# A change to a kernel

A Trainium2 kernel in raw Bass. Each change is traced through the code before it is run; then its result is given, and at the end why.

## The inputs

From the reference program:

~~~python
D_MODEL = 1024
BATCH = 1
SEQ = 512
DEPTH = 2
PLE_DIM = 256
HEAD_DIM = 64
DA_HEADS = 4
DA_V = 2 * HEAD_DIM
DA_QK = DA_HEADS * 2 * HEAD_DIM
DA_WIDTH = DA_HEADS * DA_V
MLA_HEADS = 8
MLA_NOPE = 64
MLA_ROPE = 32
MLA_V = 64
MLA_Q_RANK = 256
MLA_KV_RANK = 128
MLA_WIDTH = MLA_HEADS * MLA_V
SW_HEADS = 8
SW_KV_HEADS = 2
SW_GROUP = SW_HEADS // SW_KV_HEADS
SW_WINDOW = 128
SW_WIDTH = SW_HEADS * HEAD_DIM
N_BRANCHES = 3
REL_BUCKETS = 32
REL_MAX_DIST = 128
BIAS_HEADS = DA_HEADS + SW_HEADS
Q_BLOCK = 128
ROPE_THETA = 10000.0
EPS = 1e-6
NEG = -1e30
IN_SIZES = (DA_QK, DA_QK, DA_WIDTH, DA_WIDTH,
            MLA_Q_RANK, MLA_KV_RANK, MLA_ROPE, MLA_WIDTH,
            SW_HEADS * HEAD_DIM, SW_KV_HEADS * HEAD_DIM, SW_KV_HEADS * HEAD_DIM, SW_WIDTH,
            N_BRANCHES * D_MODEL)
IN_TOTAL = sum(IN_SIZES)
N_A_LAYERS = DEPTH // 2
N_B_LAYERS = DEPTH - N_A_LAYERS
RMS_EPS = 1e-6
RET_HEADS = D_MODEL // 256
RET_QK_DIM = D_MODEL // RET_HEADS
RET_CHUNK = 128
def setup_inputs(seed=0):
    out = dict(first_inputs(seed))
    for name, value in second_inputs(seed + 1).items():
        if name != "x":
            out[name + "_2"] = value
    return out
def setup_inputs(seed=0):
    import zlib
    import numpy as np
    out = dict(_drawn_inputs(seed))
    spreads = {}
    factors = {'mla_q_norm': 3.226,
     'sw_sinks': 3.552,
     'ret_gn_gain_2': 4.827,
     'kv_norm_2': 5.278,
     'norm_mix_post_2': 4.051,
     'norm_ffn_pre_2': 3.164,
     'norm_ffn_post_2': 4.727,
     'ffn_conv_b_2': 4.657}
    for name, (base, spread) in spreads.items():
        noise = np.random.default_rng([zlib.crc32(name.encode()), seed]).standard_normal(out[name].shape)
        drawn = base * np.exp(spread * noise) if base else spread * noise
        out[name] = __import__('jax').numpy.asarray(drawn.astype(out[name].dtype))
    for name, factor in factors.items():
        out[name] = (out[name] * factor).astype(out[name].dtype)
    return out
~~~

## The kernel

This version passes the check below. Parts that the changes do not touch are left out, as marked.

~~~python
import math
from contextlib import ExitStack, contextmanager
import numpy as np
import concourse.bass as bass
from concourse import mybir
F32 = mybir.dt.float32
F32R = mybir.dt.float32r
I32 = mybir.dt.int32
ALU = mybir.AluOpType
ACT = mybir.ActivationFunctionType
P = 128
SEQ = 512
# ... lines 13 to 27 left out
RING = 2
SLOT = 12
LBANKS = 4
# ... lines 31 to 48 left out
STREAM = []
for _l in range(DEPTH):
    STREAM += [(f"lat{_l}", 7, 8), (f"da{_l}", 16, 8), (f"mla{_l}", 8, 8), (f"sw{_l}", 8, 8),
               (f"gate{_l}", 24, 12), (f"wout{_l}", 8, 8), (f"ple{_l}", 8, 10)]
STREAM += [("ret", 48, 8), ("retout", 16, 8), ("up0", 44, 8), ("down0", 16, FH),
           ("dil", 72, 8), ("wo", 8, 8), ("up1", 44, 8), ("down1", 16, FH)]
WIDTH = [w for _, n, w in STREAM for _ in range(n)]
SEMAPHORES = (
    "loaded", "x_loaded", "scratch", "spread", "biased", "raw0", "raw1",
    "hi_done", "lo_done", "chunk_done",
# ... lines 59 to 61 left out
    "operand",
# ... lines 63 to 75 stand in the diff
    STAGES += [f"{_s}{_l}" for _s in ("mix", "ple")]
STAGES += ["ret", "ffn0", "dil", "ffn1", "end"]
N_STAGES = len(STAGES)
STAGE = {n: i for i, n in enumerate(STAGES)}
class Tally:
# ... lines 81 to 85 left out
    def up(self, name, n=1):
        self.k[name] = self.k.get(name, 0) + n
    def add(self, name, n):
        self.up(name, n)
        return n
    def one(self, name):
        return self.add(name, 1)
    def at(self, name, plus=0):
        value = self.base.get(name, 0) + self.k.get(name, 0) + plus
        assert not isinstance(value, int) or value > 0, (name, value)
        return value
# ... lines 97 to 103 left out
        before, c0 = dict(self.k), self.c
# ... lines 105 to 128 left out
def constants():
# ... lines 130 to 150 left out
    ret = (1.0 / (10000.0 ** np.linspace(0.0, 1.0, P, dtype=np.float64))).astype(f)
# ... lines 152 to 169 left out
def two_stacks_kernel(nc, d, out):
    scratch = nc.dram_tensor("bias_vectors", (2, BHEADS, RV), F32, kind="Internal").ap()
    copies = nc.dram_tensor("bias_copies", (BHEADS, P, RV), F32, kind="Internal").ap()
    with ExitStack() as ctx:
        sems = {n: ctx.enter_context(nc.semaphore(n)) for n in SEMAPHORES}
# ... lines 175 to 180 left out
        RAW = [sb(f"w_raw{s}", [P, SLOT * P]) for s in range(RING)]
        WH = [sb(f"w_hi{s}", [P, SLOT * P], F32R) for s in range(RING)]
        WL = [sb(f"w_lo{s}", [P, SLOT * P], F32R) for s in range(RING)]
# ... lines 184 to 190 left out
        TA = sb("ta", [P, SEQ])
        TB = sb("tb", [P, SEQ])
# ... lines 193 to 197 left out
        def at(name, shape, offset, dt=F32):
            size = int(np.prod(shape[1:])) * 4
            assert offset + size <= arena_bytes, (name, offset + size, arena_bytes)
            return nc.alloc_sbuf_tensor_at(name, shape, dt, offset=base + offset)
# ... lines 202 to 264 left out
        DQ = [at(f"dil_q{n}", [P, 3, SEQ], (24 + 9 * n) * T1) for n in range(2)]
        DK = [at(f"dil_k{n}", [P, 3, SEQ], (27 + 9 * n) * T1) for n in range(2)]
# ... lines 267 to 285 left out
        def _(sp):
# ... lines 287 to 294 left out
            def load(w, width, i):
                slot = t.c % RING
# ... lines 297 to 299 left out
                sp.dma_start(RAW[slot][:, 0:width * P], src).then_inc(sems[f"raw{slot}"], t.add(f"raw{slot}", 16))
                t.c += 1
            for name, n, width in STREAM:
# ... lines 303 to 310 left out
            for k in range(KT):
                t.up("x_ready")
                sp.wait_ge(sems["x_ready"], t.at("x_ready"))
                sp.dma_start(out[:, k, :], X[:, k, :]).then_inc(sems["stored"], t.add("stored", 16))
            sp.wait_ge(sems["stored"], t.at("stored"))
        @block.gpsimd
        def _(pool):
            t = Tally(pool)
            def after(stage):
                pool.wait_ge(sems["stage_pe"], stage)
                pool.wait_ge(sems["stage_act"], stage)
# ... lines 322 to 327 stand in the diff
                pool.dma_start(copies[h], scratch[0 if h < 4 else 1, h:h + 1, :].to_broadcast([P, RV])).then_inc(sems["spread"], t.add("spread", 16))
# ... lines 329 to 331 left out
            for h in range(4):
                pool.dma_start(BDA[:, h, :], window(h, P - 1, SEQ)).then_inc(sems["biased"], t.add("biased", 16))
            for h in range(8):
# ... lines 335 to 349 stand in the diff
            fetch(DS[:], d["dil_angles"][:, 1, :])
            fetch(DM[0][:], d["masks"][:, 1, SEQ - 2 * P:SEQ])
# ... lines 352 to 357 stand in the diff
                e.attention(kind, l)
# ... lines 359 to 369 left out
        def run(e):
# ... lines 371 to 381 left out
            for l in range(DEPTH):
                stage(f"mix{l}", mix, e, l)
                stage(f"ple{l}", e.ple, l)
# ... lines 385 to 397 left out
        UNITS = [(i, m) for i in range(QT) for m in range(2)]
# ... lines 399 to 401 left out
        def _(pe):
            t = Tally(pe)
            class Programs:
# ... lines 405 to 424 left out
                def products(self, bank, tile, width, hi, lo, k, start, stop):
                    slot = t.c % RING
# ... lines 427 to 432 left out
                    pe.wait_ge(sems["lo_done"], t.at("lo_done", CREDITS["lo_done"]))
                def finish(self, ins):
                    ins.then_inc(sems["chunk_done"], t.one("chunk_done"))
# ... lines 436 to 438 left out
                    pe.wait_ge(sems["evicted"], t.at("evicted", LBANKS - of))
# ... lines 440 to 467 left out
                    ins.then_inc(sems["v_turned"], t.one("v_turned"))
# ... lines 469 to 477 left out
                    pe.wait_ge(sems["evicted"], t.at("evicted", LBANKS))
# ... lines 479 to 481 left out
                def attention(self, kind, l):
# ... lines 483 to 487 left out
                        pe.wait_ge(sems["scored"], t.at("scored"))
# ... lines 489 to 496 left out
                    def t_unit(u, i):
                        _, n = key_blocks(kind, i)
# ... lines 499 to 501 left out
                        pe.wait_ge(sems["pt_copied"], t.at("pt_copied"))
# ... lines 503 to 508 left out
                        pe.wait_ge(sems["pt_copied"], t.at("pt_copied", CREDITS["pt_copied"] - ahead))
# ... lines 510 to 516 left out
                        ins.then_inc(sems["pv_done"], t.one("pv_done"))
# ... lines 518 to 539 left out
                            pe.wait_ge(sems["evicted"], t.at("evicted", LBANKS))
                        else:
                            pe.wait_ge(sems["evicted"], t.at("evicted", LBANKS - 1))
# ... lines 543 to 546 left out
                            pe.wait_ge(sems["evicted"], t.at("evicted", LBANKS - ahead))
# ... lines 548 to 552 left out
                        pe.wait_ge(sems["v_token"], t.at("v_token"))
# ... lines 554 to 556 left out
                            pe.wait_ge(sems["sum_used"], t.at("sum_used", CREDITS["sum_used"]))
# ... lines 558 to 572 left out
                                    pe.wait_ge(sems["evicted"], t.at("evicted", LBANKS - 1))
# ... lines 574 to 577 left out
                                        pe.wait_ge(sems["sum_used"], t.at("sum_used"))
# ... lines 579 to 585 left out
                                    pe.wait_ge(sems["v_token"], t.at("v_token"))
                                    pe.wait_ge(sems["o_used"], t.at("o_used"))
# ... lines 588 to 590 left out
                            pe.wait_ge(sems["evicted"], t.at("evicted", LBANKS))
# ... lines 592 to 598 left out
                                    pe.wait_ge(sems["evicted"], t.at("evicted", LBANKS - (kind == "sw")))
# ... lines 600 to 606 left out
                                        pe.wait_ge(sems["v_token"], t.at("v_token"))
                                    pe.wait_ge(sems["o_used"], t.at("o_used"))
# ... lines 609 to 651 left out
                def ple(self, l):
# ... lines 653 to 687 left out
                            pe.wait_ge(sems["evicted"], t.at("evicted", LBANKS - later))
                            if j:
                                pe.wait_ge(sems["v_token"], t.at("v_token"))
# ... lines 691 to 697 left out
                        pe.wait_ge(sems["rotated"], t.at("rotated"))
# ... lines 699 to 711 left out
                        pe.wait_ge(sems["v_token"], t.at("v_token"))
# ... lines 713 to 715 left out
                                pe.wait_ge(sems["y_copied"], t.at("y_copied", -2))
# ... lines 717 to 721 left out
                        pe.wait_ge(sems["y_copied"], t.at("y_copied"))
# ... lines 723 to 730 left out
                def dilated(self):
# ... lines 732 to 747 left out
                                pe.wait_ge(sems["v_token"], t.at("v_token"))
                            else:
                                pe.wait_ge(sems["rotated"], t.at("rotated"))
                            pe.matmul(banks[DAUX][:], PERM[:], (TA, TB)[x % 3][:], start=True, stop=True).then_inc(sems["swapped"], t.one("swapped"))
                            t.up("rotated")
                        else:
                            pe.wait_ge(sems["evicted"], t.at("evicted", LBANKS - begun))
                            pe.wait_ge(sems["rotated"], t.at("rotated"))
# ... lines 756 to 761 left out
                        pe.wait_ge(sems["scored"], t.at("scored", CREDITS["scored"] - 1))
# ... lines 763 to 767 left out
                    def t_group(u, g):
                        i, m = UNITS[u]
                        at_ = sum(key_blocks("sw" if f == 0 else "da", i)[1] for f in range(g)) * P
                        t.up("pt_copied")
                        pe.wait_ge(sems["pt_copied"], t.at("pt_copied"))
# ... lines 773 to 777 left out
                        pe.wait_ge(sems["pt_copied"], t.at("pt_copied", CREDITS["pt_copied"]))
                        if u == 0:
                            t.up("o_used")
                            pe.wait_ge(sems["o_used"], t.at("o_used"))
# ... lines 782 to 787 left out
                        ins.then_inc(sems["pv_done"], t.one("pv_done"))
# ... lines 789 to 808 left out
                            pe.wait_ge(sems["rotated"], t.at("rotated"))
# ... lines 810 to 818 left out
                    pe.wait_ge(sems["rotated"], t.at("rotated"))
# ... lines 820 to 828 left out
        def _(act):
            t = Tally(act)
            def hi_part():
                if t.c >= len(WIDTH):
                    return
                slot, n = t.c % RING, WIDTH[t.c] * P
# ... lines 835 to 838 left out
                act.copy(WH[slot][:, 0:n], RAW[slot][:, 0:n]).then_inc(sems["hi_done"], t.one("hi_done"))
# ... lines 840 to 847 left out
            class Programs:
# ... lines 849 to 857 left out
                    act.sem_inc(sems["pt_copied"], 1)
# ... lines 859 to 886 left out
                    act.wait_ge(sems["v_turned"], t.at("v_turned"))
                    act.copy(dst, banks[bank][:].rearrange("p (b k) -> p b k", b=QT)).then_inc(sems["v_token"], t.one("v_token"))
# ... lines 889 to 901 left out
                def attention(self, kind, l):
                    def e_unit(u, m):
                        _, n = key_blocks(kind, UNITS[u][0])
                        t.up("scored")
                        act.wait_ge(sems["scored"], t.at("scored", CREDITS["scored"]))
# ... lines 907 to 909 left out
                    def c_unit(n_unit, i):
                        _, n = key_blocks(kind, i)
# ... lines 912 to 914 left out
                        act.wait_ge(sems["pv_done"], t.at("pv_done"))
                        act.copy(PT[n_unit % 2][:, 0:n * P], banks[TURN][:, 0:n * P]).then_inc(sems["pt_copied"], t.one("pt_copied"))
                    def silu():
                        t.up("z_ready")
                        act.wait_ge(sems["z_ready"], t.at("z_ready"))
                        act.activation(TC[:], (NZ if kind == "mla" else TC)[:], ACT.Silu).then_inc(sems["gate"], t.one("gate"))
# ... lines 921 to 941 left out
                            act.wait_ge(sems["pv_done"], t.at("pv_done", CREDITS["pv_done"]))
                            act.wait_ge(sems["o_used"], t.at("o_used", CREDITS["o_used"]))
# ... lines 944 to 958 left out
                                act.wait_ge(sems["pv_done"], t.at("pv_done", CREDITS["pv_done"] - 1))
                                self.v_out(VT[:], VBANK)
                    t.turns(4, body)
                def gates(self, l):
                    def body(it):
                        for j in range(6):
                            hi_part()
                            t.up("gate_in")
                            act.wait_ge(sems["gate_in"], t.at("gate_in"))
                            T_ = (TA, TB)[j % 2]
                            act.activation(T_[:], T_[:], ACT.Sigmoid).then_inc(sems["gate"], t.one("gate"))
                    t.turns(4, body)
                def linear(self, parts, hi, lo, m, g, src=None):
                    if src is not None:
                        t.up("o_used", KT)
                        for k in range(KT):
                            if k == KT - 1:
                                act.wait_ge(sems["o_used"], t.at("o_used", CREDITS["o_used"]))
# ... lines 977 to 985 left out
                def ple(self, l):
# ... lines 987 to 991 left out
                    def body(it):
                        for j in range(2):
# ... lines 994 to 999 stand in the diff
                    t.turns(4, body)
                def ffn_up(self, l):
                    self.postnorm(M2)
                    self.prenorm([(HH, HL, f"ffnpre{l}")], SQ2, True)
                    def body(it):
                        for j in range(2):
# ... lines 1006 to 1009 left out
                            t.up("gate_in")
                            act.wait_ge(sems["gate_in"], t.at("gate_in"))
                            act.activation(GL[j][:], CO[j][:], ACT.Gelu_apprx_tanh).then_inc(sems["gate"], t.one("gate"))
# ... lines 1013 to 1028 left out
                            act.copy(RY[:, e, :], banks[TURN + e % 2][:]).then_inc(sems["y_copied"], t.one("y_copied"))
# ... lines 1030 to 1033 left out
                            act.wait_ge(sems["centred"], t.at("centred"))
# ... lines 1035 to 1040 left out
                            act.wait_ge(sems["gate_in"], t.at("gate_in"))
                            act.activation(RP[:, e, :], RP[:, e, :], ACT.Silu).then_inc(sems["gate"], t.one("gate"))
                    t.turns(RET_HEADS, body)
                def dilated(self):
                    def e_unit(u):
                        t.up("scored")
                        act.wait_ge(sems["scored"], t.at("scored", CREDITS["scored"]))
                        w = dil_width(UNITS[u][0])
                        act.activation(DP[u % 2][:, 0:w], DP[u % 2][:, 0:w], ACT.Exp, bias=sm(NM + u), accum_out=sm(DEN + u)).then_inc(sems["exped"], t.one("exped"))
                    def c_unit(u):
                        i, m = UNITS[u]
                        for g in range(3):
                            _, n = key_blocks("sw" if g == 0 else "da", i)
# ... lines 1054 to 1090 left out
            run(e)
# ... lines 1092 to 1105 stand in the diff
                dve.sem_inc(sems[name], 1)
                t.up(name)
            def chunk():
                t.up("chunk_done")
                dve.wait_ge(sems["chunk_done"], t.at("chunk_done", CREDITS["chunk_done"]))
            def split(hi, lo, src):
                dve.tensor_copy(hi, src).then_inc(sems["dve_step"], t.one("dve_step"))
                dve.wait_ge(sems["dve_step"], t.at("dve_step"))
                dve.tensor_tensor(lo, src, hi.bitcast(F32), ALU.subtract).then_inc(sems["dve_step"], t.one("dve_step"))
                dve.wait_ge(sems["dve_step"], t.at("dve_step"))
            def rstd(bank, n, dst=RSTD):
                t.up("summed")
                dve.wait_ge(sems["summed"], t.at("summed"))
                dve.tensor_scalar(VAR[:], banks[bank][:], 1.0 / n, EPS, ALU.mult, ALU.add).then_inc(sems["var_ready"], t.one("var_ready"))
# ... lines 1120 to 1123 left out
            class Programs:
# ... lines 1125 to 1128 left out
                    dve.wait_ge(sems["stage_dve"], t.at("stage_dve"))
# ... lines 1130 to 1136 stand in the diff
                    t.up("loaded", 144)
# ... lines 1138 to 1146 left out
                    dve.tensor_scalar(TC[:], TC[:], MAGIC, None, ALU.add).then_inc(sems["dve_step"], t.one("dve_step"))
                    dve.wait_ge(sems["dve_step"], t.at("dve_step"))
                    dve.tensor_scalar(TC[:], TC[:], -MAGIC, None, ALU.add).then_inc(sems["dve_step"], t.one("dve_step"))
                    dve.wait_ge(sems["dve_step"], t.at("dve_step"))
                    for part in (TWO_PI_A, TWO_PI_B, TWO_PI_C):
                        dve.scalar_tensor_tensor(ANG[:], TC[:], -part, ANG[:], ALU.mult, ALU.add).then_inc(sems["dve_step"], t.one("dve_step"))
                        dve.wait_ge(sems["dve_step"], t.at("dve_step"))
                    dve.tensor_scalar(TB[:], ANG[:], math.pi / 2, None, ALU.add).then_inc(sems["dve_step"], t.one("dve_step"))
# ... lines 1155 to 1157 left out
                    dve.tensor_tensor(TB[:], TB[:], TC[:], ALU.add).then_inc(sems["dve_step"], t.one("dve_step"))
# ... lines 1159 to 1166 left out
                    for l in range(DEPTH):
                        for a in range(2):
                            ins = dve.tensor_tensor_reduce(TC[:, 0:HEAD], LAM[:, l, 2 * a, :], LAM[:, l, 2 * a + 1, :], 1.0, 0.0,
                                                           ALU.mult, ALU.add, sm(MX + 2 * l + a))
# ... lines 1171 to 1177 left out
                    for l in range(DEPTH):
                        dve.tensor_tensor(sm(LAMC + l), sm(DEN + 2 * l + 1), sm(DEN + 2 * l), ALU.subtract).then_inc(sems["dve_step"], t.one("dve_step"))
                        dve.wait_ge(sems["dve_step"], t.at("dve_step"))
                        dve.tensor_scalar(sm(LAMC + l), sm(LAMC + l), -LAM_INIT[l], None, ALU.add).then_inc(sems["dve_step"], t.one("dve_step"))
# ... lines 1182 to 1186 left out
                    for n, dst in enumerate((RVF, RVW)):
                        dve.tensor_copy(dst[:, 0:RV // 2], banks[2 * n][0:BHEADS, 0:RV // 2]).then_inc(sems["dve_step"], t.one("dve_step"))
# ... lines 1189 to 1195 stand in the diff
                    if g is None:
                        ins = dve.tensor_tensor(lo[:, k, :], X[:, k, :], hi[:, k, :].bitcast(F32), ALU.subtract)
                    else:
                        ins = dve.scalar_tensor_tensor(lo[:, k, :], X[:, k, :], gain(g, k), hi[:, k, :].bitcast(F32), ALU.mult, ALU.subtract)
# ... lines 1200 to 1204 left out
                def postnorm(self, m, target=None):
                    rstd(OUTB, D)
                    for k in range(KT + 3):
                        if k < KT:
                            dve.tensor_tensor(m[:, k, :], m[:, k, :], RSTD[:], ALU.mult).then_inc(sems["dve_step"], t.one("dve_step"))
                        if 0 < k <= KT:
                            dve.wait_ge(sems["dve_step"], t.at("dve_step", -1 if k < KT else 0))
                            dve.tensor_tensor(X[:, k - 1, :], X[:, k - 1, :], m[:, k - 1, :], ALU.add).then_inc(sems["x_ready"], t.one("x_ready"))
# ... lines 1213 to 1215 left out
                def latents(self, l):
# ... lines 1217 to 1220 left out
                    def latent(bank, n, k, name, hi, lo):
                        rstd(bank, n * P, RSTD2)
                        for a in range(n):
                            dve.scalar_tensor_tensor(TC[:], LQ[:, k + a, :], gain(name, a), RSTD2[:], ALU.mult, ALU.mult).then_inc(sems["dve_step"], t.one("dve_step"))
# ... lines 1225 to 1231 stand in the diff
                        dve.tensor_tensor(dst, banks[j % LBANKS][:], RSTD[:], ALU.mult).then_inc(sems["evicted"], t.one("evicted"))
                        dve.wait_ge(sems["evicted"], t.at("evicted", CREDITS["evicted"]))
# ... lines 1234 to 1239 left out
                    t.up("v_turned")
# ... lines 1241 to 1244 left out
                    dve.tensor_tensor(KR[:], TA[:], TB[:], ALU.add).then_inc(sems["dve_step"], t.one("dve_step"))
# ... lines 1246 to 1251 left out
                def attention(self, kind, l):
                    scale = float((HEAD + ROPE) ** -0.5) if kind == "mla" else float(HEAD ** -0.5)
                    branch = ("da", "mla", "sw").index(kind)
                    def u1(u):
                        i, m = UNITS[u]
                        _, n = key_blocks(kind, i)
# ... lines 1258 to 1315 left out
                    def mla_evict(n):
# ... lines 1317 to 1328 left out
                        elif n == 4:
                            part()
                            dve.scalar_tensor_tensor(TA[:], banks[0][:], scale, SIN[:], ALU.mult, ALU.mult).then_inc(sems["evicted"], t.one("evicted"))
                            dve.wait_ge(sems["evicted"], t.at("evicted", CREDITS["evicted"]))
                            dve.tensor_tensor(AR[:], AR[:], TA[:], ALU.add).then_inc(sems["dve_step"], t.one("dve_step"))
# ... lines 1334 to 1337 left out
                    def gate_tile():
                        if kind != "mla":
                            chunk()
                            evict(TC[:], 3 if kind == "da" else 1)
                        signal("z_ready")
# ... lines 1343 to 1351 left out
                    t.up("v_turned", 0 if kind == "sw" else 4)
                    biases(0)
# ... lines 1354 to 1371 stand in the diff
                    first_units()
                    gate_tile()
                    def body(it):
                        more = not isinstance(it, int) or it < 3
                        if kind == "da":
                            for i in range(QT):
# ... lines 1378 to 1385 stand in the diff
                                if more and i == 2:
# ... lines 1387 to 1393 left out
                            t.up("pv_done", QT)
                        else:
# ... lines 1396 to 1409 stand in the diff
                                    chunk()
                                    evict(AQ[:], 0, scale)
                                    biases(it + 1)
                                elif kind == "mla":
                                    if u == 2:
                                        dve.wait_ge(sems["gate"], t.at("gate", 1))
                                    for n in {2: (0, 1), 5: (2, 3, 4, 5)}.get(u, ()):
                                        mla_evict(n)
                            t.up("pv_done", len(UNITS))
                        t.up("gate")
                        dve.wait_ge(sems["gate"], t.at("gate"))
                        dve.wait_ge(sems["pv_done"], t.at("pv_done", CREDITS["pv_done"]))
                        dve.tensor_tensor(TB[:], banks[OUTB][:], TC[:], ALU.mult).then_inc(sems["o_used"], t.one("o_used"))
                        dve.wait_ge(sems["o_used"], t.at("o_used", CREDITS["o_used"]))
                        if more:
                            gate_tile()
                        if kind == "da":
                            rstd(3, P, RSTD2)
                            signal("sum_used")
# ... lines 1429 to 1433 left out
                    if kind == "sw":
                        signal("made")
                def gates(self, l):
# ... lines 1437 to 1443 stand in the diff
                            dve.wait_ge(sems["gate"], t.at("gate"))
                            if b == 0:
                                dve.tensor_tensor(TC[:], T_[:], banks[g + 1][:], ALU.mult).then_inc(sems["evicted"], t.one("evicted"))
                                dve.wait_ge(sems["evicted"], t.at("evicted", CREDITS["evicted"]))
                            else:
                                dve.tensor_tensor(T_[:], T_[:], banks[g + 1][:], ALU.mult).then_inc(sems["evicted"], t.one("evicted"))
                                dve.wait_ge(sems["evicted"], t.at("evicted", CREDITS["evicted"]))
                                dve.tensor_tensor(TC[:], TC[:], T_[:], ALU.add).then_inc(sems["dve_step"], t.one("dve_step"))
# ... lines 1452 to 1457 left out
                def linear(self, parts, hi, lo, m, g, src=None):
                    if src is not None:
                        for k in range(KT):
                            t.up("operand_hi")
                            dve.wait_ge(sems["operand_hi"], t.at("operand_hi"))
                            dve.tensor_tensor(lo[:, k, :], src[:, k, :], hi[:, k, :].bitcast(F32), ALU.subtract).then_inc(sems["operand"], t.one("operand"))
                    dve.memset(TC[:], 0.0).then_inc(sems["dve_step"], t.one("dve_step"))
                    dve.wait_ge(sems["dve_step"], t.at("dve_step"))
# ... lines 1466 to 1472 stand in the diff
                                              G[:, bass.ds(GAINS[g] + 2 * it + j, 1)], None, ALU.mult).then_inc(sems["evicted"], t.one("evicted"))
                            dve.wait_ge(sems["evicted"], t.at("evicted", CREDITS["evicted"]))
# ... lines 1475 to 1477 left out
                            dve.tensor_tensor(TC[:], TC[:], (TA, TB)[j][:], ALU.add).then_inc(sems["dve_step"], t.one("dve_step"))
                            dve.wait_ge(sems["dve_step"], t.at("dve_step"))
                    t.turns(4, body)
                def ple(self, l):
# ... lines 1482 to 1484 left out
                    for k in range(2):
                        dve.tensor_copy(PH[:, k, :], PX[:, k, :]).then_inc(sems["dve_step"], t.one("dve_step"))
                        dve.wait_ge(sems["dve_step"], t.at("dve_step"))
                        dve.tensor_tensor(PL[:, k, :], PX[:, k, :], PH[:, k, :].bitcast(F32), ALU.subtract).then_inc(sems["operand"], t.one("operand"))
# ... lines 1489 to 1495 stand in the diff
                            T_ = (TA, TB)[j]
# ... lines 1497 to 1504 stand in the diff
                    for n in range(2):
                        dve.memset(GE[n][:, 0:2], 0.0).then_inc(sems["dve_step"], t.one("dve_step"))
                        dve.wait_ge(sems["dve_step"], t.at("dve_step"))
                    def body(it):
                        for j in range(2):
# ... lines 1510 to 1516 stand in the diff
                            dve.tensor_tensor(GE[j][:, 2:SEQ + 2], banks[2 * j][:], RSTD[:], ALU.mult).then_inc(sems["evicted"], t.one("evicted"))
                            dve.wait_ge(sems["evicted"], t.at("evicted", CREDITS["evicted"]))
                            dve.tensor_scalar(CO[j][:], GE[j][:, 0:SEQ], conv(0), conv(3), ALU.mult, ALU.add).then_inc(sems["dve_step"], t.one("dve_step"))
                            dve.wait_ge(sems["dve_step"], t.at("dve_step"))
# ... lines 1521 to 1527 stand in the diff
                            t.up("gate")
                            dve.wait_ge(sems["gate"], t.at("gate"))
# ... lines 1530 to 1535 left out
                def retention(self):
                    self.prenorm([(HH, HL, "mixpre0")])
                    t.up("stage_loads", 48)
                    dve.wait_ge(sems["stage_loads"], t.at("stage_loads"))
# ... lines 1540 to 1546 stand in the diff
                                dve.tensor_tensor((TA, TB)[a][:], banks[b + a][:], RSTD[:], ALU.mult).then_inc(sems["evicted"], t.one("evicted"))
                                dve.wait_ge(sems["evicted"], t.at("evicted", CREDITS["evicted"]))
# ... lines 1549 to 1552 left out
                            dve.tensor_tensor(dst[:, 0, :], dst[:, 0, :], TC[:], ALU.subtract).then_inc(sems["rotated"], t.one("rotated"))
                            dve.wait_ge(sems["rotated"], t.at("rotated"))
# ... lines 1555 to 1557 left out
                            dve.wait_ge(sems["dve_step"], t.at("dve_step"))
# ... lines 1559 to 1565 stand in the diff
                                dve.wait_ge(sems["v_turned"], t.at("v_turned", -1))
# ... lines 1567 to 1573 left out
                        def gate_tile(e):
                            chunk()
# ... lines 1576 to 1582 stand in the diff
                        dve.tensor_scalar(VAR[:], banks[S0][:], 1.0 / RET_V, None, ALU.mult).then_inc(sems["dve_step"], t.one("dve_step"))
                        dve.wait_ge(sems["dve_step"], t.at("dve_step"))
                        for e in range(4):
# ... lines 1586 to 1594 stand in the diff
                            gn = G[:, bass.ds(GAINS["gn"] + 4 * h + e, 1)]
                            dve.scalar_tensor_tensor(TC[:], RY[:, e, :], gn, RSTD2[:], ALU.mult, ALU.mult).then_inc(sems["dve_step"], t.one("dve_step"))
                            dve.wait_ge(sems["dve_step"], t.at("dve_step"))
                            t.up("gate")
                            dve.wait_ge(sems["gate"], t.at("gate"))
# ... lines 1600 to 1605 left out
                def dilated(self):
# ... lines 1607 to 1610 left out
                    def evict(par, x):
# ... lines 1612 to 1617 left out
                        dve.wait_ge(sems["evicted"], t.at("evicted", CREDITS["evicted"]))
                        if x % 3 < 2:
                            signal("operand")
                            dst, T_ = ((DQ, TA), (DK, TB))[x % 3]
# ... lines 1622 to 1629 left out
                    def u1(u):
# ... lines 1631 to 1633 left out
                        if u >= 2:
                            t.up("turned", 3)
                            dve.wait_ge(sems["turned"], t.at("turned", CREDITS["turned"]))
                        at_ = 0
                        for g in range(3):
                            w = key_blocks("sw" if g == 0 else "da", i)[1] * P
                            full = 2 * P if g == 0 else SEQ
                            passed()
                            dve.tensor_tensor_reduce(DP[u % 2][:, at_:at_ + w], banks[DSCORES[g]][:, 0:w],
                                    DM[g][:, full - w:full], 1.0, LOWEST, ALU.add, ALU.max, sm((MX, RC1, ES)[g] + u)).then_inc(sems["dve_step"], t.one("dve_step"))
                            dve.wait_ge(sems["dve_step"], t.at("dve_step"))
                            at_ += w
# ... lines 1646 to 1649 left out
                        dve.tensor_scalar(sm(NM + u), sm(MX + u), -1.0, None, ALU.mult).then_inc(sems["scored"], t.one("scored"))
# ... lines 1651 to 1657 left out
                    def pair(par, more, it):
                        nxt = 1 - par
                        for u in range(len(UNITS)):
# ... lines 1661 to 1670 stand in the diff
                                u2(u + 1)
# ... lines 1672 to 1674 left out
                        t.up("pv_done", len(UNITS))
                        dve.wait_ge(sems["pv_done"], t.at("pv_done", CREDITS["pv_done"]))
                        z = bass.ds(2 * it + par, 1)
                        dve.tensor_scalar(DO[:, z, :].rearrange("p o n -> p (o n)"), banks[OUTB][:], 1.0, None, ALU.mult).then_inc(sems["o_used"], t.one("o_used"))
                        if more:
# ... lines 1680 to 1686 stand in the diff
                        if x % 3 < 2:
# ... lines 1688 to 1797 left out
~~~

## The check

Each version is built for the chip and then run in the instruction-level simulator with its race detector on. The run must end, and the outputs must be finite and agree with the reference within bounds. A version can fail by a data race, a semaphore race, a deadlock, NaN or inf, wrong values, a read of memory that it has not written, or a refusal by the build. The simulator fills memory that was never written with NaN and refuses most reads of bytes that still belong to an earlier tile. The race detector takes semaphore waits and drains, with what follows from them, as order. Queue order serves between TensorE's matmuls and transposes, except in the row-tile case below; on another engine it does not order a compute instruction's write after an earlier compute instruction's read, whatever the distance. It also counts as data races, when nothing orders them, two engines on one PSUM bank and 32-partition quadrant, reads included; two matmuls from different row tiles of one tiling mode into one bank and quadrant; and two Pool instructions in which different Q7 cores both read or both write the same 16 partitions, the cores being counted from each operand's start partition. A wait on an engine's compute instruction covers its earlier compute instructions. Most reads of SBUF or PSUM bytes last written under another tensor's name are refused, padding included.

## Change 1, to the kernel above

~~~diff
--- before.py
+++ after.py
@@ -63,13 +63,13 @@
     "operand_hi", "m_ready", "x_ready",
     "made",
     "s_ready", "scored", "exped", "probs", "turned", "pt_copied", "pv_done", "o_used", "sum_used",
-    "v_turned", "v_token", "z_ready", "gate_in", "gate", "swapped", "rotated", "y_copied", "centred",
+    "v_turned", "v_token", "added", "z_ready", "gate_in", "gate", "swapped", "rotated", "y_copied", "centred",
     "small",
     "stage_pe", "stage_act", "stage_dve",
     "stage_loads", "stored", "waits_passed",
 )
 CREDITS = {"chunk_done": RING, "lo_done": RING, "evicted": LBANKS, "scored": 2, "turned": 4,
-           "pt_copied": 1, "pv_done": 2, "o_used": 1, "sum_used": 1}
+           "pt_copied": 1, "pv_done": 2, "o_used": 1, "sum_used": 1, "added": 2}
 ALIASES = {"slot_free": "chunk_done", "raw_free": "lo_done"}
 STAGES = ["setup"]
 for _l in range(DEPTH):
@@ -322,6 +322,21 @@
                 pool.wait_ge(sems["stage_dve"], stage)
             def fetch(dst, src):
                 pool.dma_start(dst, src).then_inc(sems["stage_loads"], t.add("stage_loads", 16))
+            def lows(n):
+                for _ in range(n):
+                    slot, w = t.c % RING, WIDTH[t.c] * P
+                    t.up("hi_done")
+                    pool.wait_ge(sems["hi_done"], t.at("hi_done"))
+                    pool.tensor_tensor(WL[slot][:, 0:w], RAW[slot][:, 0:w], WH[slot][:, 0:w].bitcast(F32), ALU.subtract).then_inc(sems["lo_done"], t.one("lo_done"))
+                    t.c += 1
+            def lows_up_to(name):
+                at_ = 0
+                for s_, n, _ in STREAM:
+                    if s_ == name:
+                        break
+                    at_ += n
+                lows(at_ + 1 - t.c)
+            pool.sem_inc(sems["lo_done"], RING)
             t.up("scratch", 32)
             pool.wait_ge(sems["scratch"], t.at("scratch"))
             for h in range(BHEADS):
@@ -335,15 +350,19 @@
                 pool.dma_start(BSW[:, h % 4, h // 4 * 2 * P:(h // 4 + 1) * 2 * P],
                         window(4 + h, SEQ // 2 + P - 1, 2 * P)).then_inc(sems["biased"], t.add("biased", 16))
             for l in range(DEPTH):
+                lows_up_to(f"lat{l}")
                 after(STAGE[f"mix{l}"])
                 for h in range(8):
                     fetch(sm(SINK + 2 * (h % 4) + h // 4), d["sw_sinks"][l:l + 1, h:h + 1].to_broadcast([P, 1]))
+                lows_up_to(f"ple{l}")
                 after(STAGE[f"ple{l}"])
                 fetch(PX[:], d["p_t"][l])
+            lows_up_to("ret")
             after(STAGE["ret"])
             fetch(RC[:], d["ret_angles"][:, 0, :])
             fetch(RS[:], d["ret_angles"][:, 1, :])
             fetch(RD[:], d["decay"].rearrange("h p n -> p h n"))
+            lows_up_to("dil")
             after(STAGE["dil"])
             pool.wait_ge(sems["x_ready"], 4 * KT)
             fetch(DC[:], d["dil_angles"][:, 0, :])
@@ -352,6 +371,7 @@
             fetch(DM[1][:], d["masks"][:, 2, :])
             fetch(DM[2][:], d["masks"][:, 3, :])
             fetch(PERM[:], d["perm"])
+            lows(len(WIDTH) - t.c)
         def mix(e, l):
             e.latents(l)
             for kind in ("da", "mla", "sw"):
@@ -994,6 +1014,8 @@
                             hi_part()
                             t.up("chunk_done")
                             act.wait_ge(sems["chunk_done"], t.at("chunk_done", CREDITS["chunk_done"]))
+                            t.up("added")
+                            act.wait_ge(sems["added"], t.at("added"))
                             act.activation((TA, TB)[j][:], banks[2 * j][:], ACT.Sigmoid).then_inc(sems["gate"], t.one("gate"))
                     t.k["chunk_done"] = t.c - 1
                     t.up("operand", 10)
@@ -1092,14 +1114,6 @@
         @block.vector
         def _(dve):
             t = Tally(dve)
-            def lo_part():
-                if t.c >= len(WIDTH):
-                    return
-                slot, n = t.c % RING, WIDTH[t.c] * P
-                t.up("hi_done")
-                dve.wait_ge(sems["hi_done"], t.at("hi_done"))
-                dve.tensor_tensor(WL[slot][:, 0:n], RAW[slot][:, 0:n], WH[slot][:, 0:n].bitcast(F32), ALU.subtract).then_inc(sems["lo_done"], t.one("lo_done"))
-                t.c += 1
             def passed():
                 dve.sem_inc(sems["waits_passed"], 1)
             def signal(name):
@@ -1130,7 +1144,7 @@
                 def end(self):
                     dve.drain().then_inc(sems["stage_dve"], t.one("stage_dve"))
                 def setup(self):
-                    for n, c in (("lo_done", RING), ("evicted", LBANKS), ("scored", 2), ("o_used", 1), ("sum_used", 1)):
+                    for n, c in (("evicted", LBANKS), ("added", 2), ("scored", 2), ("o_used", 1), ("sum_used", 1)):
                         dve.sem_inc(sems[n], c)
                     dve.memset(ONES[:], 1.0).then_inc(sems["dve_step"], t.one("dve_step"))
                     dve.wait_ge(sems["dve_step"], t.at("dve_step"))
@@ -1189,7 +1203,6 @@
                         dve.wait_ge(sems["dve_step"], t.at("dve_step"))
                         dve.tensor_copy(dst[:, RV // 2:RV], banks[2 * n + 1][0:BHEADS, 0:RV // 2]).then_inc(sems["operand"], t.one("operand"))
                         dve.wait_ge(sems["operand"], t.at("operand"))
-                    lo_part()
                 def lo_tile(self, k, hi, lo, g=None):
                     t.up("operand_hi")
                     dve.wait_ge(sems["operand_hi"], t.at("operand_hi"))
@@ -1225,7 +1238,6 @@
                             dve.wait_ge(sems["dve_step"], t.at("dve_step"))
                             split(hi[:, a, :], lo[:, a, :], TC[:])
                     for j, dst in enumerate((LQ[:, 0, :], LQ[:, 1, :], LQ[:, 2, :], TA[:], TB[:], CK[:], VF[:])):
-                        lo_part()
                         if j == 0:
                             rstd(OUTB, D)
                         chunk()
@@ -1354,18 +1366,13 @@
                     sinks(0)
                     if kind == "da":
                         for j, dst in enumerate((AQ, AK, VF)):
-                            lo_part()
                             chunk()
                             evict(dst[:], j, (scale, None, None)[j])
-                        lo_part()
                     elif kind == "sw":
-                        lo_part()
                         chunk()
                         evict(AQ[:], 0, scale)
                     else:
-                        lo_part()
                         mla_evict(0)
-                        lo_part()
                         for n in range(1, 6):
                             mla_evict(n)
                         dve.wait_ge(sems["evicted"], t.at("evicted", CREDITS["evicted"]))
@@ -1378,8 +1385,6 @@
                                 if more or i + 1 < QT:
                                     u1((2 * i + 2) % len(UNITS))
                                     u1((2 * i + 3) % len(UNITS))
-                                if more:
-                                    lo_part()
                                 if more or i + 1 < QT:
                                     u2((2 * i + 2) % len(UNITS))
                                     u2((2 * i + 3) % len(UNITS))
@@ -1396,14 +1401,10 @@
                             for u in range(len(UNITS)):
                                 if more or u + 1 < len(UNITS):
                                     u2((u + 1) % len(UNITS))
-                                if kind == "sw" and u == 0:
-                                    lo_part()
                                 if more and u == 6:
                                     sinks(it + 1)
                                 if more or u + 2 < len(UNITS):
                                     u1((u + 2) % len(UNITS))
-                                if kind == "sw" and more and u == 1 or kind == "mla" and more and u in (0, 2):
-                                    lo_part()
                                 if not more:
                                     continue
                                 if kind == "sw" and u == 5:
@@ -1437,7 +1438,6 @@
                     def body(it):
                         for j in range(6):
                             b, g, T_ = j % 3, 2 * (j % 2), (TA, TB)[j % 2]
-                            lo_part()
                             chunk()
                             dve.tensor_tensor(T_[:], banks[g][:], RSTD[:], ALU.mult).then_inc(sems["gate_in"], t.one("gate_in"))
                             t.up("gate")
@@ -1466,7 +1466,6 @@
                     def body(it):
                         for j in range(2):
                             for c in range(parts):
-                                lo_part()
                                 chunk()
                             n = bass.ds(2 * it + j, 1)
                             dve.tensor_scalar(m[:, n, :].rearrange("p o n -> p (o n)"), banks[j][:],
@@ -1489,7 +1488,6 @@
                         dve.wait_ge(sems["operand"], t.at("operand"))
                     def body(it):
                         for j in range(2):
-                            lo_part()
                             chunk()
                             t.up("gate")
                             dve.wait_ge(sems["gate"], t.at("gate"))
@@ -1497,8 +1495,8 @@
                             dve.tensor_tensor(T_[:], T_[:], banks[2 * j + 1][:], ALU.mult).then_inc(sems["evicted"], t.one("evicted"))
                             dve.wait_ge(sems["evicted"], t.at("evicted", CREDITS["evicted"]))
                             xn = X[:, bass.ds(2 * it + j, 1), :].rearrange("p o n -> p (o n)")
-                            dve.tensor_tensor(xn, xn, T_[:], ALU.add).then_inc(sems["dve_step"], t.one("dve_step"))
-                            dve.wait_ge(sems["dve_step"], t.at("dve_step"))
+                            dve.tensor_tensor(xn, xn, T_[:], ALU.add).then_inc(sems["added"], t.one("added"))
+                            dve.wait_ge(sems["added"], t.at("added", CREDITS["added"]))
                     t.turns(4, body)
                 def ffn_up(self, l):
                     self.postnorm(M2, (HH, HL, f"ffnpre{l}"))
@@ -1510,7 +1508,6 @@
                             def conv(c):
                                 k = GAINS[f"conv{l}"] + c * FT + 2 * it + j
                                 return G[:, bass.ds(k, 1)]
-                            lo_part()
                             if j == 0:
                                 t.once(it, lambda: rstd(OUTB, D))
                             chunk()
@@ -1521,7 +1518,6 @@
                             dve.scalar_tensor_tensor(CO[j][:], GE[j][:, 1:SEQ + 1], conv(1), CO[j][:], ALU.mult, ALU.add).then_inc(sems["dve_step"], t.one("dve_step"))
                             dve.wait_ge(sems["dve_step"], t.at("dve_step"))
                             dve.scalar_tensor_tensor(CO[j][:], GE[j][:, 2:SEQ + 2], conv(2), CO[j][:], ALU.mult, ALU.add).then_inc(sems["gate_in"], t.one("gate_in"))
-                            lo_part()
                             chunk()
                             dve.tensor_tensor(TA[:], banks[2 * j + 1][:], RSTD[:], ALU.mult).then_inc(sems["evicted"], t.one("evicted"))
                             dve.wait_ge(sems["evicted"], t.at("evicted", CREDITS["evicted"]))
@@ -1540,7 +1536,6 @@
                     def body(h):
                         for dst, b in ((RQ, 0), (RK, 2)):
                             for a in range(2):
-                                lo_part()
                                 if b + a == 0:
                                     t.once(h, lambda: rstd(OUTB, D))
                                 chunk()
@@ -1559,7 +1554,6 @@
                             dve.tensor_tensor(dst[:, 1, :], dst[:, 1, :], TC[:], ALU.add).then_inc(sems["rotated"], t.one("rotated"))
                             dve.wait_ge(sems["rotated"], t.at("rotated"))
                         for j in range(4):
-                            lo_part()
                             chunk()
                             t.up("v_turned")
                             if j:
@@ -1576,7 +1570,6 @@
                             dve.tensor_tensor(RP[:, e, :], banks[e][:], RSTD[:], ALU.mult).then_inc(sems["evicted"], t.one("evicted"))
                             dve.wait_ge(sems["evicted"], t.at("evicted", CREDITS["evicted"]))
                             signal("gate_in")
-                        lo_part()
                         gate_tile(0)
                         t.up("small", 5)
                         dve.wait_ge(sems["small"], t.at("small"))
@@ -1586,9 +1579,7 @@
                             dve.tensor_tensor(RY[:, e, :], RY[:, e, :], VAR[:], ALU.subtract).then_inc(sems["centred"], t.one("centred"))
                             dve.wait_ge(sems["centred"], t.at("centred"))
                         for e in range(1, 3):
-                            lo_part()
                             gate_tile(e)
-                        lo_part()
                         rstd(S0 + 1, RET_V, RSTD2)
                         gate_tile(3)
                         for e in range(4):
@@ -1661,10 +1652,8 @@
                             if u + 1 < len(UNITS):
                                 u1(u + 1)
                             if more:
-                                lo_part()
                                 if u == 0:
                                     evict(nxt, 0)
-                                    lo_part()
                                 if u % 3 < 2:
                                     rotate(nxt, u)
                             if u + 1 < len(UNITS):
@@ -1680,7 +1669,6 @@
                             u1(0)
                             u2(0)
                     for x in range(9):
-                        lo_part()
                         if x == 0:
                             rstd(OUTB, D)
                         evict(0, x)
~~~

### Trace

1. The diff, in order:
   - Semaphore `added` is declared with credit 2.
   - Pool gains `lows`/`lows_up_to`, which read `RAW` and `WH`, write `WL`, wait on `hi_done` and increment `lo_done`. Its `sem_inc` supplies the `RING` credit. Calls sit before each `after(...)`, with one at the end.
   - ACT `ple` gains a wait on `added` before its sigmoid into `TA`/`TB`.
   - DVE loses the `lo_part` definition. Its setup drops the `lo_done` credit and adds the `added` credit.
   - Every `lo_part()` call is removed (setup, latents, attention, gates, linear, ple, ffn_up, retention, dilated).
   - The ple add now increments `added` instead of `dve_step`.

2. Are the operands legal on Pool? `pool.tensor_tensor(WL..., RAW..., WH....bitcast(F32), subtract)` has three SBUF operands, all from partition 0 over 128 partitions. No PSUM is touched. The Trainium skill's "GPSIMD Engine Reference" gives each core the same 16 partitions in such ops, so two of these instructions never put different cores on one partition. Widths are at most 12*128 = 1536 elements, the slot size. `WL` stays F32R as before. Legal.

3. Slot order for `WL`, chunk 0: SP loads `RAW[0]`, ACT copies to `WH[0]` and increments `hi_done` to 1. Pool waits for 1, subtracts, and takes `lo_done` from 2 to 3. PE waits with credit 2, so it waits for 3. For chunk 2 in slot 0, SP must reload `RAW[0]` behind `raw_free`, an alias of `lo_done`. ACT's wait for slot freedom is in lines 835 to 838, left out; ACT writes the same `WH[slot]` as before, and that order does not come from DVE. PE's `chunk_done` reaches ACT, then `hi_done` reaches Pool, so rewriting `WL[0]` follows PE's reads. Last chunk: the index is 421, and the `lo_done` value is 424.

4. Do the counts match? Per layer: 7+16+8+8+24+8+8 = 79, so 158 for two. The rest is 48+16+44+16+72+8+44+16 = 264. The total is 422. Pool is unrolled, and its last call takes `len(WIDTH) - t.c`. The `t.c` of DVE now stays 0; in the printed DVE lines only `lo_part` used it. `turns` records `c0`, with its body left out; a difference of 0 is a multiple of `RING`.

5. Can `lo_done` be met by different increments? Both the credit and all later increments come from Pool, the credit first, before the wait on `scratch` and before any subtraction. The old DVE credit is removed, so no doubling occurs. The semaphore has one source and rises only.

6. Can Pool block itself at a stage? `lows_up_to("lat0")` does `lows(1)`, matching the one removed at the end of setup. Was the lead always one chunk?
   - da: 4 before the loop, plus 3 trips of 4, gives 16.
   - mla: 2 plus 3 of 2 gives 8.
   - sw: 1 plus 4 plus 3 gives 8.
   - gates: 4 trips of 6 give 24.
   - ret: 4+4+1+2+1 = 12, times 4 heads, gives 48.
   - dil: 9 first, then 8+1 for each of 7 further blocks, gives 72.

   So each stage ends with exactly the first chunk of the next stage prepared. Pool does that same chunk before `after(stage)`. For ple0, Pool goes through `at_ + 1 = 72` chunks; the mix stage consumes 71. PE, ACT and DVE can then reach their stage counters. The fetches that follow are issued without waiting for completion, and the next `lows` proceeds.

7. The dil branch also holds `pool.wait_ge(sems["x_ready"], 4 * KT)` ahead of the second dil chunk. `x_ready` rises by 8 per `postnorm`. The printed ones are reached through ffn_up; ple and dilated have their opening lines left out, but the value 4*KT fits ple0, ple1, ffn0 and the opening of dil. `postnorm` needs `rstd(OUTB, D)` and elementwise work only, with no weight chunk. No cycle shows there.

8. Removed waits matter in both directions. First, ACT used to learn of DVE progress through `lo_done`, then PE, then `chunk_done`. In ple, ACT writes `TA` again at chunk 3, while DVE may still be in `xn + T_` of chunk 1. DVE now increments `added` from 2 to 3 at that add. ACT's third `t.up` waits for 3. Chunk 4 waits for 4, so `TB` is covered; the eighth waits for 8, covering add 6. In layer 1 the first wait is for 9, when adds 1 to 7 are in, and 10 needs add 8. Chunks 1 and 2 of layer 0 pass on the credit, but their products need the operands that DVE made after its last linear use of `TA`/`TB`. DVE's own wait is 3 for the first add, with credit 2, which is consistent. ACT's added wait needs only an add two chunks back, whose inputs are already finished by then: no cycle.

9. Other tiles that ACT writes and DVE reads:
   - Gates: the sigmoid waits for `gate_in`, issued after DVE's earlier read of `T_`.
   - ffn_up: `GL[j]` is rewritten after `gate_in`, later in DVE order than the old read.
   - Attention: `TC` is rewritten by `silu` after `z_ready`, signalled after the multiply whose `o_used` is waited.
   - Retention: `RY[:, e, :]` for head h+1 needs PE work that waits on `rotated` of h+1, issued after DVE's last read for head h.
   - `RP` goes through `gate_in`.

   All of these have direct chains.

10. Did DVE lose an order after ACT through `hi_done`? `TA`/`TB`, `CO` and `RP` are rewritten by DVE after its `gate` waits. For mla, `NZ` is rewritten behind `dve.wait_ge(sems["gate"], t.at("gate", 1))` at u == 2, which remains. `DP` in dilated is rewritten behind `turned` from unit 2 on, and at units 0 and 1 of a later block behind `pv_done`. These waits survive.

11. Did PE lose an order after DVE in PSUM? Projection banks use `evicted`, score banks in attention and dilated `scored`, `OUTB` uses `o_used`, the da sum bank `sum_used`, and the swap bank `rotated`. In latents and ffn_up, `rstd(OUTB, D)` precedes the first eviction, so an `evicted` wait covers it. In retention, the reads of `S0` and `S0 + 1` precede `rotated` of the next head. Several PE lines are left out; the printed ones keep these chains.

12. `X` after ple: the removed `lo_part` of the last chunk stood before the last add, so it never ordered that add for the next stage; the change of semaphore name takes nothing printed away. The DVE still waits for its add before proceeding.

13. Weighing: no fault follows from the printed lines. The riskiest access is ACT's sigmoid rewriting `TA`/`TB` in ple, closed by `act.wait_ge(sems["added"], t.at("added"))`. The remaining risk is an order in left-out lines that leaned on `lo_part`. The forecast is that the version passes.

Verdict before the run: it passes the check (chance of passing: 80 in 100).

### Result

The version passed the check. It also gave the right result on a Trainium2 chip.

## Why change 1 passed

A near version failed with a data race:

~~~text
RaceCondition: Single-core race (core 0)
WRITE(ta) without proper synchronization with prior op READ(ta) which is DVE instruction #824, but this WRITE is only synchronized with DVE instructions through #823.
Prior Instruction I-19610 : DVE TensorTensor wait:S[evicted]>=92 out=[dt.float32@x_res_set:[[4096, 128], [1, 512]]] in=[dt.float32@x_res_set:[[4096, 128], [1, 512]], dt.float32@ta_set:[[512, 128], [1, 512]]] op=AluOpType.add  update:S[dve_step]++1
[cut]
~~~

From that version to this one:

~~~diff
--- before.py
+++ after.py
@@ -64,5 +64,5 @@
     "made",
     "s_ready", "scored", "exped", "probs", "turned", "pt_copied", "pv_done", "o_used", "sum_used",
-    "v_turned", "v_token", "z_ready", "gate_in", "gate", "swapped", "rotated", "y_copied", "centred",
+    "v_turned", "v_token", "added", "z_ready", "gate_in", "gate", "swapped", "rotated", "y_copied", "centred",
     "small",
     "stage_pe", "stage_act", "stage_dve",
@@ -70,5 +70,5 @@
 )
 CREDITS = {"chunk_done": RING, "lo_done": RING, "evicted": LBANKS, "scored": 2, "turned": 4,
-           "pt_copied": 1, "pv_done": 2, "o_used": 1, "sum_used": 1}
+           "pt_copied": 1, "pv_done": 2, "o_used": 1, "sum_used": 1, "added": 2}
 ALIASES = {"slot_free": "chunk_done", "raw_free": "lo_done"}
 STAGES = ["setup"]
@@ -1015,4 +1015,6 @@
                             t.up("chunk_done")
                             act.wait_ge(sems["chunk_done"], t.at("chunk_done", CREDITS["chunk_done"]))
+                            t.up("added")
+                            act.wait_ge(sems["added"], t.at("added"))
                             act.activation((TA, TB)[j][:], banks[2 * j][:], ACT.Sigmoid).then_inc(sems["gate"], t.one("gate"))
                     t.k["chunk_done"] = t.c - 1
@@ -1143,5 +1145,5 @@
                     dve.drain().then_inc(sems["stage_dve"], t.one("stage_dve"))
                 def setup(self):
-                    for n, c in (("evicted", LBANKS), ("scored", 2), ("o_used", 1), ("sum_used", 1)):
+                    for n, c in (("evicted", LBANKS), ("added", 2), ("scored", 2), ("o_used", 1), ("sum_used", 1)):
                         dve.sem_inc(sems[n], c)
                     dve.memset(ONES[:], 1.0).then_inc(sems["dve_step"], t.one("dve_step"))
@@ -1494,6 +1496,6 @@
                             dve.wait_ge(sems["evicted"], t.at("evicted", CREDITS["evicted"]))
                             xn = X[:, bass.ds(2 * it + j, 1), :].rearrange("p o n -> p (o n)")
-                            dve.tensor_tensor(xn, xn, T_[:], ALU.add).then_inc(sems["dve_step"], t.one("dve_step"))
-                            dve.wait_ge(sems["dve_step"], t.at("dve_step"))
+                            dve.tensor_tensor(xn, xn, T_[:], ALU.add).then_inc(sems["added"], t.one("added"))
+                            dve.wait_ge(sems["added"], t.at("added", CREDITS["added"]))
                     t.turns(4, body)
                 def ffn_up(self, l):
~~~

The place most likely to break is `ple`. There ACT's sigmoid rewrites `TA`/`TB` while DVE's add `xn, xn, T_` may still be reading them.

In the kernel before the change, DVE ran `lo_part()` for chunk 3 after waiting for add 1. PE waited for that `lo_done`, and ACT for the resulting `chunk_done`, so the sigmoid of chunk 3 followed add 1. With the low parts on Pool, that chain no longer contains the add.

The near version had no `added`. Its message names DVE #824, the add reading `ta`, which incremented `dve_step`, and says the later write is synchronized only through #823. #823 is likely the multiply that incremented `evicted`. The writer is not named; it is likely ACT's next sigmoid into `TA`.

Here the add increments `added`, and ACT runs `act.wait_ge(sems["added"], t.at("added"))` first. With credit 2, the third sigmoid needs 3, which is add 1; the fourth needs 4, which is add 2.

The deciding rule, from the check's statement and the message: a write on another engine needs a semaphore chain from the earlier read itself, from a later compute instruction of the reading engine, or from a drain behind the read, and a chain from the preceding instruction does not cover it. The chip run of this version was right; no chip run of the near version is shown.

The trace in hindsight. Step 8 decided it: it found that the add was no longer reached through `lo_done`, and its values 3, 4, 8, 9 and 10 recount correctly. So do 422 chunks, the final `lo_done` of 424, and the 72 chunks up to `ple0`. 

Step 2 took the width bound from `SLOT`, though the value of `FH` is left out. Step 3 left ACT's slot wait open. Step 7 inferred the `x_ready` count partly from left-out openings, and step 11 rested on PE lines only partly printed. The pass settles for the checker that none of these hides a fault in this version.

To carry over. When weight-preparation work moves off an engine, list which of that engine's reads were ordered before another engine's writes only through the moved increment. Check that each such read, such as the final add on a shared temporary, has its own increment, or one on a later compute instruction or drain of its engine, that the writer waits for, directly or through other engines.
